# A change to a kernel

A Trainium2 kernel in raw Bass. Each change is traced through the code before it is run; then its result is given, and at the end why.

## The inputs

From the reference program:

~~~python
D_MODEL = 1024
BATCH = 1
SEQ = 512
DEPTH = 1
CHUNK = 64
POOL_GROUPS = 4
POOL_WINDOWS = (2, 4, 8, 16)
POOL_WIDTH = D_MODEL // 2
POOL_GROUP_DIM = POOL_WIDTH // POOL_GROUPS
SB_HEAD_DIM = 64
SB_HEADS = D_MODEL // 128
SB_WIDTH = SB_HEADS * SB_HEAD_DIM
SB_BLOCK = 128
MEM_LEN = 256
X_HEADS = 4
X_HEAD_DIM = D_MODEL // 16
X_WIDTH = X_HEADS * X_HEAD_DIM
N_BRANCHES = 3
D_FF = -(-8 * D_MODEL // (3 * 256)) * 256
RMS_EPS = 1e-6
IN_WIDTH = POOL_WIDTH + 3 * SB_WIDTH + X_WIDTH + N_BRANCHES * D_MODEL
DEPTH_2 = 2
N_MIXERS = 2
N_HGRN_LAYERS = (DEPTH_2 + 1) // 2
N_MLA_LAYERS = DEPTH_2 // 2
HGRN_EXPAND = 128
HGRN_HEADS = D_MODEL // HGRN_EXPAND
HGRN_VDIM = D_MODEL // HGRN_HEADS
HGRN_CHUNK = 64
MLA_HEADS = D_MODEL // 128
MLA_NOPE = 128
MLA_ROPE = 64
MLA_QK_HEAD = MLA_NOPE + MLA_ROPE
MLA_V_HEAD = 128
MLA_Q_LORA = D_MODEL // 4
MLA_KV_LORA = D_MODEL // 4
ROPE_THETA = 10000.0
Q_BLOCK = 128
D_FF_2 = 2816
FFN_CONV = 3
_drawn_inputs = setup_inputs
def setup_inputs(seed=0):
    out = dict(first_inputs(seed))
    for name, value in second_inputs(seed + 1).items():
        if name != "x":
            out[name + "_2"] = value
    return out
def setup_inputs(seed=0):
    import zlib
    import numpy as np
    out = dict(_drawn_inputs(seed))
    spreads = {}
    factors = {'pool_scale': 3.601,
     'norm_mem': 8.0,
     'norm_mix_post': 3.002,
     'norm_ffn_pre': 2.834,
     'norm_ffn_post': 4.221,
     'norm_mix_2': 5.392,
     'norm_ffn_2': 4.335,
     'hgrn_out_norm_2': 7.423,
     'mla_q_a_norm_2': 8.0,
     'mla_kv_a_norm_2': 8.0,
     'mla_q_norm_2': 8.0,
     'mla_k_norm_2': 8.0,
     'ffn_conv_b_2': 8.0}
    for name, (base, spread) in spreads.items():
        noise = np.random.default_rng([zlib.crc32(name.encode()), seed]).standard_normal(out[name].shape)
        drawn = base * np.exp(spread * noise) if base else spread * noise
        out[name] = __import__('jax').numpy.asarray(drawn.astype(out[name].dtype))
    for name, factor in factors.items():
        out[name] = (out[name] * factor).astype(out[name].dtype)
    return out
~~~

## The kernel

This version passes the check below. Parts that the changes do not touch are left out, as marked.

~~~python
from contextlib import ExitStack
import numpy as np
import concourse.bass as bass
from concourse import mybir
P = 128
S = 512
D = 1024
KD = D // P
M = 256
FF = 2816
NFF = FF // P
GROUPS = (12, NFF - 12)
EPS = 1e-6
NEG = -1.0e30
TB = S // P
TILE = S
# ... lines 17 to 24 left out
LEVELS = (64, 32, 16, 8, 4, 2, 1)
ZOFF = (0, 512, 1024, 896)
ZW = 1280
# ... lines 28 to 52 left out
    def mark(self, *event):
        self.n += 1
        assert self.table.setdefault(event, self.n) == self.n, event
        return self.sem, 1
    def at(self, *event):
        return self.sem, self.table[event] if self.counted else 0
class NoInstruction:
    def then_inc(self, sem, by):
        return self
# ... lines 62 to 71 left out
    def wait_ge(self, sem, value):
        if self.real and self.met.get(id(sem), 0) < value:
            self.met[id(sem)] = value
            self.op.wait_ge(sem, value)
# ... lines 76 to 79 left out
class Memory:
# ... lines 81 to 95 left out
        self.rstd = sb("rstd", TILE)
        self.rstd2 = self.big[:, 19 * TILE:20 * TILE]
        self.small = sb("small", 64)
        self.g_bank = ctx.enter_context(nc.psum_tensor("ps_gemm", [P, 4 * 512], F32))
        self.a_bank = ctx.enter_context(nc.psum_tensor("ps_attend", [P, 4 * 512], F32))
        self.T = Signal(sem("s_tensor_done"))
        self.A = Signal(sem("s_scalar_done"))
        self.V = Signal(sem("s_vector_done"))
# ... lines 104 to 117 left out
    def col(self, name, k=0, n=1):
        c = COL[name] + k
        return self.par[:, c:c + n]
    def gb(self, b, w=512, off=0):
        return self.g_bank[:, b * 512 + off:b * 512 + off + w]
    def ab(self, b, w=512, off=0):
        return self.a_bank[:, b * 512 + off:b * 512 + off + w]
    def bank(self, b, w=512):
# ... lines 126 to 152 left out
def unit_of(m, *event):
    return m.U.table[event] - 1
def high_to(m, s, u):
    while s.unit <= min(u, m.n_units - 1):
        high(m, s)
# ... lines 158 to 167 left out
        ins = t.op.matmul(out, m.wh[:, c:c + P], xl, start=False, stop=stop and n == len(pairs) - 1,
                          skip_group_check=True)
# ... lines 170 to 175 left out
        ins = products(m, t, out, base, pairs, start=q == 0, stop=q == 3)
# ... lines 177 to 189 left out
def pe_wide(m, t, kb, events, xh, xl, bank=None, half=()):
    bank = bank or m.gb
# ... lines 192 to 194 left out
        ins = products(m, t, tokens(bank(b), half), base, [(kb, tokens(xh[:, sl], half), tokens(xl[:, sl], half))],
                       start=kb == 0 and half != (1,), stop=kb == KD - 1)
# ... lines 197 to 203 left out
    s.op.activation(out, ps, ACT.Ln, bias=m.col("eps"), scale=1.0 / size).then_inc(*m.A.mark(*event, "ln"))
    s.wait_ge(*m.A.at(*event, "ln"))
    s.op.activation(out, out, ACT.Exp, scale=-0.5).then_inc(*m.A.mark(*event))
def pe_split_sum(m, t, event, out, ones, parts):
    for n, x in enumerate(parts):
        ins = t.op.matmul(out, ones, x, start=n == 0, stop=n == 1, skip_group_check=True)
    ins.then_inc(*m.T.mark(*event))
def act_operand(m, s, stage, j, src, hi, gain, width=TILE):
    s.op.activation(hi, src, ACT.Identity, scale=gain).then_inc(*m.A.mark(stage, "high", j))
    act_square(m, s, stage, j, src, width)
def act_square(m, s, stage, j, src, width=TILE):
# ... lines 215 to 224 left out
def dve_operand(m, v, stage, j, src, hi, lo, gain, width=TILE):
# ... lines 226 to 240 left out
def pe_norm_start(m, t, stage, events):
    if stage == "hgrn":
        t.wait_ge(*m.A.at("ffn0out", "rstd", 1))
    for kb, half in pieces(stage):
# ... lines 245 to 247 left out
        pe_wide(m, t, kb, events, m.nh, m.nl, half=half)
# ... lines 249 to 267 left out
def act_norm_start(m, s, stage, first):
    first = unit_of(m, *first)
    high_to(m, s, first + WIDE + (3 if stage == "ffn0" else 1))
    s.tables(LOGEXP)
    s.wait_ge(*m.T.at(stage, "total"))
    act_rstd(m, s, (stage, "rstd"), m.rstd[:, :], m.ab(3), D)
    if not stage.startswith("ffn"):
        high_to(m, s, first + 2 * WIDE - (stage == "hgrn"))
        s.ahead = True
def dve_scaled(m, v, dst, ps, scale=1.0):
    if scale == 1.0:
# ... lines 279 to 284 stand in the diff
    ins.then_inc(*m.T.mark(*event))
MEMORY_PARTS = ((0, 2), (2, 4), (4, 8))
def memory_part(j):
    return [a <= j < b for a, b in MEMORY_PARTS].index(True)
def memory_tiles(m, j):
    mem = m.big[:, 4 * TILE:8 * TILE]
# ... lines 291 to 296 stand in the diff
        for kb in range(KD):
            if j == 0:
                t.wait_ge(*m.V.at("first", "low"))
                if kb == KD // 2:
                    take_unit(m, t)
            _, hi, lo = memory_tiles(m, kb)
            t.wait_ge(*m.V.at("mem", "low", kb))
            ins = products(m, t, m.ab(j // 2, M, (j % 2) * M), base, [(kb, hi, lo)], start=kb == 0 and j % 2 == 0,
# ... lines 305 to 319 left out
def act_start(m, s):
    def highs(stage, tiles):
        for j in tiles:
            (src, hi, _), gain = start_tile(m, stage, j)
            s.wait_ge(*((m.s_x[j // 2], 16) if stage == "in" else (m.s_mem[memory_part(j)], 16)))
            s.op.activation(hi, src, ACT.Identity, scale=gain).then_inc(*m.A.mark(stage, "high", j))
# ... lines 326 to 333 left out
    for half in range(2):
        sl = slice(half * UNIT // 2, (half + 1) * UNIT // 2)
        ins = s.op.activation(m.wh[:, sl], m.raw[:, sl], ACT.Copy)
        if half == 0:
            ins.then_inc(*m.A.mark("first", "high"))
# ... lines 339 to 352 left out
def dve_start(m, v):
# ... lines 354 to 357 left out
    def weights(units):
        for u in units:
            sl = slice(u % SLOTS * UNIT, (u % SLOTS + 1) * UNIT)
            v.wait_ge(m.s_hi, u + 1)
            v.op.tensor_tensor(m.wl[:, sl], m.raw[:, sl], m.wh[:, sl].bitcast(F32), ALU.subtract).then_inc(m.s_lo, 1)
    def sums(stage, out):
        for j in range(1, KD):
            v.wait_ge(*m.A.at(stage, "square", j))
            if j > 1:
# ... lines 367 to 372 stand in the diff
    lows("mem", range(1))
    sl = slice(UNIT // 2, UNIT)
    v.wait_ge(m.s_hi, 1)
    v.op.tensor_tensor(m.wl[:, sl], m.raw[:, sl], m.wh[:, sl].bitcast(F32), ALU.subtract).then_inc(m.s_lo, 1)
# ... lines 377 to 384 left out
def dve_memory_values(m, v):
    v.wait_ge(*m.A.at("mem", "rstd"))
# ... lines 387 to 393 left out
def act_memory_values(m, s):
    s.wait_ge(*m.T.at("mem", "values"))
    s.op.activation(m.big[:, 4 * M:6 * M], m.ab(2), ACT.Copy).then_inc(*m.A.mark("mem", "values"))
# ... lines 397 to 400 left out
    src, dst = p, a
    for _ in range(g + 1):
        src, dst = dst, (b if dst is a else a)
    return p, a, b, src, dst
def pe_pool(m, t, g):
    bank = pool_bank(g)
    *_, src, _ = pool_tiles(m, g)
    t.wait_ge(*m.V.at("pool", "mixed", g))
    t.op.matmul(m.gb(bank), m.col("w_mix", g * P, P), src, start=True, stop=True).then_inc(*m.T.mark("pool", g))
# ... lines 410 to 413 left out
    s.op.activation(dst, m.gb(pool_bank(g)), ACT.Identity, scale=m.col("pool_scale", g))\
# ... lines 415 to 433 left out
    src, dst = p, a
# ... lines 435 to 441 left out
        src, dst = dst, (b if dst is a else a)
# ... lines 443 to 450 left out
def pe_cross(m, t):
    keys, vals, xq, prob, pt = cross_tiles(m)
    def tile(tb, half):
        bank = pool_bank(tb + 1)
# ... lines 455 to 460 left out
    def scores(tb):
# ... lines 462 to 472 left out
    for tb in range(TB):
# ... lines 474 to 515 left out
def act_cross(m, s):
    _, _, _, prob, pt = cross_tiles(m)
# ... lines 518 to 525 left out
    for tb in range(TB):
# ... lines 527 to 529 left out
        for h in range(4):
            ins = s.op.activation(prob[:, h * M:(h + 1) * M], m.a_bank[:, h * M:(h + 1) * M], ACT.Exp,
                                  bias=nb[:, h:h + 1], scale=0.125, accum_out=sm[:, h:h + 1])
# ... lines 533 to 572 left out
    for tb in range(TB):
# ... lines 574 to 609 left out
        ins = s.op.activation(stick_stacks(m, hh)[1][rows[0 if own else 1], :], q[rows[0], :], ACT.Copy)
# ... lines 611 to 616 left out
        ins = s.op.activation(stick_stacks(m, hh)[0][own, :], k[own, :], ACT.Copy)
# ... lines 618 to 633 left out
        ins = v.op.tensor_tensor(keys[other, :], k[own, :], keys[own, :].bitcast(F32), ALU.subtract)
# ... lines 635 to 656 left out
        ins = t.op.matmul(zb[:, ZOFF[kb]:ZOFF[kb] + P], ident, mask, start=False, stop=False, skip_group_check=True)
# ... lines 658 to 682 left out
    for half in range(2):
# ... lines 684 to 730 left out
    s.op.activation(x, x, ACT.Exp, scale=-1.0).then_inc(*m.A.mark("stick", "exp", i, hh))
    s.wait_ge(*m.A.at("stick", "exp", i, hh))
    s.op.activation(x, x, ACT.Ln, bias=m.col("one")).then_inc(*m.A.mark("stick", "ln", i, hh))
# ... lines 734 to 744 left out
def act_stick(m, s, i):
    vtok = stick_tiles(m)[3]
    keep = [m.rstd2, m.ss[:, :]]
    first = unit_of(m, "stick", "v", i) - 2
# ... lines 749 to 887 left out
def pe_project_mix(m, t):
    hi, lo = m.bigr[:, 0:8 * TILE], m.bigr[:, 8 * TILE:16 * TILE]
# ... lines 890 to 896 left out
    for half in range(2):
# ... lines 898 to 912 left out
def pe_half_total(m, t, stage, half):
    t.wait_ge(*m.V.at(stage, "sum", KD - 1, half))
    pe_sum_over_partitions(m, t, (stage, "total", half), half_total(m, stage, half), tokens(m.ss[:, :], (half,)))
# ... lines 916 to 928 left out
def act_project_mix(m, s):
    first = unit_of(m, "mixed", 0)
# ... lines 931 to 953 left out
    return m.bank(j) if stage == "hgrn" and j >= WIDE else m.big_tile(j)
def act_post_norm(m, s, before, stage, gain):
    late = fourth_unit(m, stage)
    for n, (j, half) in enumerate(pieces(stage)):
        src, hi, _ = residual_tile(m, j)
        s.wait_ge(*m.V.at(stage, "residual", j, *half))
        s.op.activation(tokens(hi, half), tokens(src, half), ACT.Identity, scale=m.col(gain, j))\
# ... lines 961 to 983 left out
def dve_last_branch(m, v, post_gain):
    j, h, f = KD - 1, residual_tile(m, KD - 1)[0], m.big_tile(KD - 1)
    for half in ((0,), (1,)):
        v.op.scalar_tensor_tensor(out=tokens(f, half), in0=last_mixed(m, *half), scalar=m.col(post_gain, j),
                                  in1=tokens(m.rstd2, half), op0=ALU.mult, op1=ALU.mult)\
            .then_inc(*m.V.mark("ffn0", "branch", j, *half))
    v.wait_ge(*m.V.at("ffn0", "branch", j, 1))
    v.op.tensor_tensor(h, h, f, ALU.add).then_inc(*m.V.mark("ffn0", "residual", j))
def dve_post_norm(m, v, before, stage, post_gain, gain):
    todo = pieces(stage)
    def low(j, half):
        if stage == "hgrn" and j >= GPSIMD_LOWS:
            return
        src, hi, lo = (tokens(x, half) for x in residual_tile(m, j))
        v.wait_ge(*m.A.at(*piece_event(stage, "high", j, half)))
        v.op.scalar_tensor_tensor(out=lo, in0=src, scalar=m.col(gain, j), in1=hi.bitcast(F32), op0=ALU.mult,
                                  op1=ALU.subtract).then_inc(*m.V.mark(*piece_event(stage, "low", j, half)))
    if stage == "ffn0":
        low(*todo[0])
    for n, (j, half) in enumerate(todo):
# ... lines 1004 to 1012 left out
    if stage == "ffn0":
        dve_unit_low(m, v, fourth_unit(m, stage))
    if stage == "hgrn":
        for j in range(1, VECTOR_SUMS + 1):
# ... lines 1017 to 1019 left out
            v.op.tensor_tensor(m.ss[:, :], m.ss[:, :], square_place(m, j), ALU.add).then_inc(*m.V.mark(stage, "sum", j))
    else:
        for j in range(1, KD):
            dve_square_sum(m, v, stage, j)
# ... lines 1024 to 1030 stand in the diff
    v.wait_ge(m.s_lo, u)
    v.op.tensor_tensor(m.wl[:, sl], m.raw[:, sl], m.wh[:, sl].bitcast(F32), ALU.subtract).then_inc(m.s_lo, 1)
def ffn_first(n, g, idx, half):
# ... lines 1034 to 1044 left out
def pe_down_bank_free(m, t, n, g, b):
# ... lines 1046 to 1050 left out
    elif g:
        t.wait_ge(*m.A.at(stage, "kept", 0, b))
    else:
        t.wait_ge(*m.A.at(stage, "rstd"))
# ... lines 1055 to 1113 left out
def act_ffn(m, s, n):
# ... lines 1115 to 1119 left out
    for g, count in enumerate(GROUPS):
        s.tables(SILU)
        for idx in range(count):
            for half in range(2):
                y, c = ffn_y(m, n, idx, half), 22 * half + tile0 + idx
                s.wait_ge(*m.V.at(stage, "scaled", g, idx, half))
                if n:
# ... lines 1127 to 1130 left out
                    s.op.activation(y, m.sq_tile(half), ACT.Identity, bias=m.col(f"conv_b{n - 1}", c),
                                    scale=m.col(f"conv_w{n - 1}", 88 + c)).then_inc(*m.A.mark(stage, "tap2", g, idx, half))
# ... lines 1133 to 1148 left out
        for j in range(KD):
            if n == 0 and g == 0:
                s.wait_ge(*ffn_out(m, stage, g, j))
                s.op.activation(m.big_tile(j), m.bank(j), ACT.Copy).then_inc(*m.A.mark(stage, "kept", g, j))
# ... lines 1153 to 1161 left out
            elif n == 1 and g:
                h, hi, _ = residual_tile(m, j)
# ... lines 1164 to 1167 left out
        for half in range(2):
            act_half_rstd(m, s, "ffn0out", half)
def dve_ffn(m, v, n):
# ... lines 1171 to 1175 left out
    for g, count in enumerate(GROUPS):
        for idx in range(count):
# ... lines 1178 to 1180 left out
            for half in range(2):
# ... lines 1182 to 1185 left out
                if n:
# ... lines 1187 to 1191 left out
                    v.op.scalar_tensor_tensor(out=y[:, 2:S], in0=u[:, 0:S - 2], scalar=w(0), in1=y[:, 2:S], op0=ALU.mult,
                                              op1=ALU.add).then_inc(*m.V.mark(stage, "tap0", g, idx, half))
# ... lines 1194 to 1196 left out
            hi, lo = ffn_operand(m, idx)
            v.wait_ge(*m.A.at(stage, "high", g, idx))
            v.op.tensor_tensor(lo, x, hi.bitcast(F32), ALU.subtract).then_inc(*m.V.mark(stage, "low", g, idx))
        if n == 1 and g == 0:
            dve_rope(m, v)
        for j in range(KD):
            f, (h, _, _) = m.big_tile(j), residual_tile(m, j)
            if n == 0 and g:
                out = branch_tile(m, "hgrn", j)
                v.wait_ge(*ffn_out(m, stage, g, j))
                v.wait_ge(*m.A.at(stage, "kept", 0, KD - 1))
                if j < KD - 1:
                    v.op.tensor_tensor(out, f, m.bank(j), ALU.add).then_inc(*m.V.mark(stage, "kept", g, j))
# ... lines 1210 to 1215 left out
            elif n:
# ... lines 1217 to 1219 left out
                v.op.tensor_tensor(h, h, m.bank(j), ALU.add).then_inc(*m.V.mark(stage, "residual", g, j))
        tile0 += count
def dve_last_kept(m, v):
    f, ps = m.big_tile(KD - 1), m.bank(KD - 1)
    for half in range(2):
        out = tokens(ps, (half,))
        v.op.tensor_tensor(out, tokens(f, (half,)), out, ALU.add).then_inc(*m.V.mark("ffn0", "kept", 1, KD - 1, half))
        if half == 0:
            dve_square_sum(m, v, "ffn0out", KD - 2)
            dve_half_sum(m, v, "ffn0out", 0)
# ... lines 1230 to 1237 stand in the diff
    v.op.tensor_tensor(h, h, ps, ALU.add).then_inc(*m.V.mark(stage, "residual", j))
    for k in ((j - 1,) if j < KD - 1 else (j - 1, j)):
        if k >= 0:
            src, hi, lo = residual_tile(m, k)
            dve_operand(m, v, stage, k, src, hi, lo, m.col(gain, k))
def pe_fourth_tile(m, t, stage, tile, quarters):
# ... lines 1244 to 1246 left out
    ins = products(m, t, m.gb(3), base, pairs, start=not begun, stop=begun)
    if begun:
        ins.then_inc(*m.U.mark(stage, "projected", WIDE))
# ... lines 1250 to 1253 left out
        pe_tile(m, t, (stage, "projected", j), m.gb(j % 4), *rest)
    for j in (4, 5, 6):
        t.wait_ge(*m.V.at(stage, "residual", j))
def act_project_out(m, s, stage, gain):
    first = unit_of(m, stage, "projected", 0)
    for j in range(KD):
        high_to(m, s, first + max(j + 3, 4))
        h, hi, _ = residual_tile(m, j)
# ... lines 1262 to 1266 left out
def dve_raw_bounds(m, v):
    raw = m.col("hgrn_lb", 0, 8)
    v.op.tensor_tensor(m.small[:, 24:32], raw, raw, ALU.subtract).then_inc(*m.V.mark("bounds", "raw"))
# ... lines 1270 to 1312 left out
def pe_attend(m, t, i):
    x = Head(m, i)
    bank = out_bank(m, i)
# ... lines 1316 to 1324 left out
        ins = t.op.matmul(bank[:, (c + 1) * P:(c + 1) * P + b - a], x.vtok[:, c * P:(c + 1) * P], x.cross[:, a:b], start=False,
                          stop=c == 2, skip_group_check=True)
# ... lines 1327 to 1329 left out
def pe_finish(m, t, i):
    hi, lo, ones = head_squares(m)
# ... lines 1332 to 1367 left out
    for kk, qq, out, first in ((kb[:, 0:P], qf[:, P:2 * P], 0, 1), (x.k0, qf[:, 2 * P:3 * P], 128, 0),
                               (x.k0, x.q3, 256, 0), (kb[:, P:2 * P], qf[:, 2 * P:3 * P], 384, 0),
                               (kb[:, P:2 * P], x.q3, 512, 1), (kb[:, 2 * P:3 * P], qf[:, 3 * P:4 * P], 640, 0)):
        ins = t.op.matmul(m.ab(1, P, out), kk, qq, start=bool(first), stop=False, skip_group_check=True)
    ins.then_inc(*m.T.mark("hgrn", "cross", i))
def pe_head(m, t, i):
# ... lines 1374 to 1378 left out
        pe_tile(m, t, ("hgrn", "f", i + 1), f_bank(m, i + 1), m.nh, m.nl)
    def q_tile(quarters):
        t.wait_ge(*(m.A.at("hgrn", "o", i - 1) if i else m.V.at("hgrn", "q", 0)))
        pe_tile(m, t, ("hgrn", "q", i + 1), m.gb(1), m.nh, m.nl, quarters)
# ... lines 1383 to 1385 left out
        pe_tile(m, t, ("hgrn", "g", i), m.gb(3), m.nh, m.nl, quarters)
    def v_tile(quarters):
        t.wait_ge(*m.A.at("hgrn", "vtok", i))
        pe_tile(m, t, ("hgrn", "v", i + 1), m.gb(2), m.nh, m.nl, quarters)
# ... lines 1390 to 1430 left out
    for n in range(4, len(LEVELS)):
# ... lines 1432 to 1434 left out
                pe_project_step(m, t, n - 1)
        elif i:
# ... lines 1437 to 1442 stand in the diff
        t.wait_ge(*m.A.at("hgrn", "o", KD - 2))
        t.wait_ge(*m.A.at("hgrn", "vtok", KD - 1))
    pe_wide(m, t, kb, [("ffn1", "projected", j) for j in range(WIDE)], m.bigr[:, 0:8 * TILE], m.bigr[:, 8 * TILE:16 * TILE])
# ... lines 1446 to 1458 left out
def act_attend(m, s, i):
# ... lines 1460 to 1465 left out
    s.op.activation(x.o, out_bank(m, i), ACT.Copy).then_inc(*m.A.mark("hgrn", "o", i))
    if i < KD - 1:
        s.wait_ge(*m.A.at("hgrn", "head_square", i))
        s.op.activation(head_squares(m)[0], m.ss[:, :], ACT.Copy).then_inc(*m.A.mark("hgrn", "square_high", i))
# ... lines 1470 to 1475 left out
def act_high_out(m, s, i):
    s.wait_ge(*m.V.at("hgrn", "gated", i))
    s.op.activation(m.high_tile(i), Head(m).o, ACT.Copy).then_inc(*m.A.mark("hgrn", "high_out", i))
# ... lines 1479 to 1486 left out
    s.op.activation(tmp, tmp, ACT.Exp, scale=-1.0).then_inc(*m.A.mark("hgrn", "f_exp", i))
    s.wait_ge(*m.A.at("hgrn", "f_exp", i))
    s.op.activation(tmp, tmp, ACT.Ln, bias=m.col("one")).then_inc(*m.A.mark("hgrn", "f_ln", i))
    s.wait_ge(*m.A.at("hgrn", "f_ln", i))
    s.op.activation(tmp, tmp, ACT.Exp, scale=-1.0).then_inc(*m.A.mark("hgrn", "f", i))
# ... lines 1492 to 1499 left out
    s.op.activation(tile, tile, ACT.Silu).then_inc(*m.A.mark("hgrn", what, i))
# ... lines 1501 to 1563 left out
    before = level_before(i, n, 4)
# ... lines 1565 to 1567 left out
    v.op.tensor_tensor(x1, g1, mid, ALU.subtract).then_inc(*m.V.mark("hgrn", "distances", i, n))
# ... lines 1569 to 1574 left out
    v.op.tensor_tensor(xs, xs, left_and_right(x.pair, w), ALU.mult).then_inc(*m.V.mark("hgrn", "factors", i, n))
# ... lines 1576 to 1594 left out
    v.op.tensor_scalar(x.key, x.tmp, -1.0, 1.0, ALU.mult, ALU.add).then_inc(*m.V.mark("hgrn", "key", i))
    v.op.tensor_scalar(x.tmp, x.tmp, 2.0 ** -63, None, ALU.max).then_inc(*m.V.mark("hgrn", "forget", i))
# ... lines 1597 to 1633 left out
    v.op.tensor_tensor(x.o, x.o, x.sg, ALU.mult).then_inc(*m.V.mark("hgrn", "gated", i))
# ... lines 1635 to 1641 left out
    v.op.tensor_tensor(x.qf, x.qs, x.eg, ALU.mult).then_inc(*m.V.mark("hgrn", "qf", i))
    v.wait_ge(*m.A.at("hgrn", "to_end", i))
    v.op.tensor_tensor(x.kb, x.kb, x.key, ALU.mult).then_inc(*m.V.mark("hgrn", "decayed", i))
# ... lines 1645 to 1648 left out
def dve_head_square_low(m, v, i):
    hi, lo, _ = head_squares(m)
# ... lines 1651 to 1653 left out
    v.op.tensor_tensor(lo, m.ss[:, :], hi.bitcast(F32), ALU.subtract).then_inc(*m.V.mark("hgrn", "square_low", i))
# ... lines 1655 to 1731 left out
def dve_rope(m, v):
# ... lines 1733 to 1747 left out
    v.op.tensor_scalar(k, k, magic, None, ALU.subtract).then_inc(*m.V.mark("rope", "reduced", 0))
# ... lines 1749 to 1757 left out
    v.op.tensor_scalar(cos, cos, -2.0, 1.0, ALU.mult, ALU.add).then_inc(*m.V.mark("rope"))
MLA_SIZE = 192
R64 = slice(0, 64)
SOFF = (896, 1024, 512, 0)
class Latent:
    def __init__(self, m, h=0):
        t = m.big_tile
        self.kr, self.krsq, self.krot = t(0), t(1), t(2)
        self.qrr, self.kn, self.krn = t(5 + h % 2), t(7), t(9)
        parts = lambda k: (m.nh[:, k * TILE:(k + 1) * TILE], m.nl[:, k * TILE:(k + 1) * TILE])
        self.q_parts, self.k_parts, self.kr_parts = parts(1 + h % 2), parts(5), parts(6)
# ... lines 1769 to 1774 stand in the diff
        self.squares = [t(5), t(6), t(3), t(4)]
        self.values = [m.rstd2, m.rstd[:, :], t(8), t(10), t(0), t(17), m.sq_tile(1), m.col("scan_keep", 0, S)]
        self.probs = [m.big[:, 12 * TILE + o:12 * TILE + o + w] for o, w in ((0, 128), (128, 256), (384, 384), (768, 512))]
        self.pt = m.big[:, 12 * TILE + ZW:12 * TILE + 2 * ZW]
        self.ident, self.mask = m.nl[:, 0:P], m.nl[:, P:2 * P]
        self.high = lambda k: m.high_tile(k)
        self.low = lambda k: m.high_tile(4 + k)
R128 = slice(64, 128)
def pe_latent(m, t):
    x = Latent(m)
    def total(j, bank, src):
# ... lines 1786 to 1794 left out
def act_latent_rstd(m, s, j, out, bank):
    s.wait_ge(*m.T.at("mla", "total_in", j))
    s.op.activation(out, m.ab(bank), ACT.Ln, bias=m.col("eps2"), scale=1.0 / 256).then_inc(*m.A.mark("mla", "ln_in", j))
    s.wait_ge(*m.A.at("mla", "ln_in", j))
    s.op.activation(out, out, ACT.Exp, scale=-0.5).then_inc(*m.A.mark("mla", "rstd_in", j))
def act_latent(m, s):
    x = Latent(m)
    first = unit_of(m, "mla", "in", 0)
# ... lines 1803 to 1807 left out
    def parts(j):
        s.wait_ge(*m.V.at("mla", "normed_in", j))
        s.op.activation(x.high(j), x.latent[j], ACT.Copy).then_inc(*m.A.mark("mla", "high_in", j))
# ... lines 1811 to 1829 left out
def dve_latent(m, v):
# ... lines 1831 to 1862 left out
    v.wait_ge(*m.A.at("mla", "rstd"))
# ... lines 1864 to 1873 left out
def act_key_rope(m, s):
    x = Latent(m)
    s.wait_ge(*m.T.at("mla", "key_rope"))
    s.op.activation(x.krot, m.gb(3), ACT.Copy).then_inc(*m.A.mark("mla", "key_rope"))
# ... lines 1878 to 1880 left out
def pe_front(m, t, h):
    x = Latent(m)
# ... lines 1883 to 1888 stand in the diff
        else:
            t.wait_ge(*m.V.at("mla", "normed_in", FRONT_BANK[name]))
# ... lines 1891 to 1894 left out
def act_front(m, s, h):
    x = Latent(m, h)
    for name in front_order(h):
        s.wait_ge(*m.U.at("mla", "front", name, h))
        if name == "k":
            if h:
                s.wait_ge(*m.T.at("mla", "total_k", h - 1))
            s.op.activation(x.sqk, m.gb(2), ACT.Square).then_inc(*m.A.mark("mla", "square_k", h))
        elif name == "q":
# ... lines 1904 to 1949 stand in the diff
    x = Latent(m, h)
    s.wait_ge(*m.T.at("mla", "total_k", h))
    s.wait_ge(*(m.V.at("mla", "k_rope", h - 1) if h else m.V.at("mla", "normed_in", 3)))
    act_rstd(m, s, ("mla", "rstd_k", h), x.rk, m.gb(3), MLA_SIZE)
# ... lines 1954 to 1960 stand in the diff
    x = Latent(m, h)
    v.wait_ge(*m.A.at("mla", "rstd_k", h))
    v.op.scalar_tensor_tensor(out=x.kn, in0=m.gb(2), scalar=m.col("g_k", 0), in1=x.rk, op0=ALU.mult, op1=ALU.mult)\
# ... lines 1964 to 1966 left out
    v.op.tensor_tensor(x.krn, x.krot, x.rk, ALU.mult).then_inc(*m.V.mark("mla", "k_rope", h))
def act_rotary_high(m, s, h):
    x = Latent(m, h)
    s.wait_ge(*m.V.at("mla", "r_sum", h))
    if h > 1:
        s.wait_ge(*m.T.at("mla", "scores", h - 2, 1))
    s.op.activation(x.r_stack[R64, :], x.qrr[R64, :], ACT.Copy).then_inc(*m.A.mark("mla", "r_high", h))
def dve_rotary_low(m, v, h):
    x = Latent(m, h)
    v.wait_ge(*m.A.at("mla", "r_high", h))
    v.op.tensor_tensor(x.r_stack[R128, :], x.qrr[R64, :], x.r_stack[R64, :].bitcast(F32), ALU.subtract)\
        .then_inc(*m.V.mark("mla", "r_low", h))
def act_key_high(m, s, h):
    x = Latent(m, h)
    if h:
        s.wait_ge(*m.T.at("mla", "scores", h - 1, 1))
    s.wait_ge(*m.V.at("mla", "normed", h))
# ... lines 1984 to 1994 stand in the diff
    for tb in blocks:
        bank = m.ab(tb)
        if half:
            t.wait_ge(*m.A.at("mla", "values", half - 1, tb))
# ... lines 1999 to 2002 left out
        else:
            t.wait_ge(*m.A.at("mla", "rstd"))
        t.wait_ge(*m.V.at("mla", "low_in", 3))
        for kb in range(2):
            c = base + kb * 4 * P
            hi, lo = (part(2 + kb)[:, tb * P:(tb + 1) * P] for part in (x.high, x.low))
            t.op.matmul(bank, hi, m.wh[:, c:c + 4 * P], start=kb == 0, stop=False, skip_group_check=True)
            t.op.matmul(bank, lo, m.wh[:, c:c + 4 * P], start=False, stop=False, skip_group_check=True)
            ins = t.op.matmul(bank, hi, m.wl[:, c:c + 4 * P], start=False, stop=kb == 1, skip_group_check=True)
        ins.then_inc(*(m.U if tb == TB - 1 else m.T).mark("mla", "values", half, tb))
    if TB - 1 in blocks:
        t.unit += 1
def act_values(m, s, half, blocks):
    x = Latent(m)
    for tb in blocks:
        s.wait_ge(*(m.U if tb == TB - 1 else m.T).at("mla", "values", half, tb))
        s.op.activation(x.values[4 * half + tb], m.ab(tb), ACT.Copy)\
            .then_inc(*m.A.mark("mla", "values", half, tb))
def pe_scores(m, t, h):
    x = Latent(m, h)
# ... lines 2023 to 2029 stand in the diff
    for qb in (3, 2, 0, 1):
        n = (qb + 1) * P
# ... lines 2032 to 2037 stand in the diff
        t.op.matmul(out, q_lo[:, qb * P:n], k_hi[:, 0:n], start=False, stop=False, skip_group_check=True)
        for keys in x.kr_parts:
            t.op.matmul(out, x.r_stack[:, qb * P:n], keys[:, 0:n], start=False, stop=False, skip_group_check=True)
        ins = t.op.matmul(m.ab(0, P, SOFF[qb] + qb * P), x.ident, x.mask, start=False, stop=True, skip_group_check=True)
        if qb != 2:
            ins.then_inc(*m.T.mark("mla", "scores", h, qb))
def act_softmax(m, s, h):
    x = Latent(m, h)
    nb, sm = m.small[:, 4:8], m.small[:, 8:12]
    for qb in (3, 2, 0, 1):
        s.wait_ge(*m.V.at("mla", "bias", h, 0 if qb == 2 else qb))
        if h:
            s.wait_ge(*m.T.at("mla", "probs", h - 1))
        s.op.activation(x.probs[qb], m.ab(0, (qb + 1) * P, SOFF[qb]), ACT.Exp, bias=nb[:, qb:qb + 1],
                        scale=x.rq[:, qb:qb + 1], accum_out=sm[:, qb:qb + 1]).then_inc(*m.A.mark("mla", "exp", h, qb))
def dve_maxima(m, v, h):
    x = Latent(m, h)
    mx, nb = (m.small[:, o:o + TB] for o in (0, 4))
    v.wait_ge(*m.A.at("mla", "rq", h))
    for qb in (3, 2, 0, 1):
        v.wait_ge(*m.T.at("mla", "scores", h, 0 if qb == 2 else qb))
        v.op.tensor_reduce(mx[:, qb:qb + 1], m.ab(0, (qb + 1) * P, SOFF[qb]), AX_X, ALU.max)\
            .then_inc(*m.V.mark("mla", "max", h, qb))
        v.wait_ge(*m.V.at("mla", "max", h, qb))
        v.op.scalar_tensor_tensor(out=nb[:, qb:qb + 1], in0=mx[:, qb:qb + 1], scalar=-1.0, in1=x.rq[:, qb:qb + 1],
                                  op0=ALU.mult, op1=ALU.mult).then_inc(*m.V.mark("mla", "bias", h, qb))
# ... lines 2064 to 2072 left out
def pe_probs(m, t, h):
    x = Latent(m)
    t.wait_ge(*m.V.at("mla", "probs", h))
    for qb in range(TB):
        for kb in range(qb + 1):
            ins = t.op.transpose(m.ab(0, P, ZOFF[kb] + (qb - kb) * P), x.probs[qb][:, kb * P:(kb + 1) * P],
                                 m.col("ident", 0, P))
    ins.then_inc(*m.T.mark("mla", "probs", h))
def act_probs(m, s, h):
    x = Latent(m)
# ... lines 2083 to 2093 stand in the diff
                          start=kb == 0, stop=kb == 3, skip_group_check=True)
    ins.then_inc(*m.T.mark("mla", "out", h))
def act_keep(m, s, h):
    s.wait_ge(*m.T.at("mla", "out", h))
    s.op.activation(m.high_tile(8 + h), m.ab(3), ACT.Copy).then_inc(*m.A.mark("mla", "kept", h))
def dve_keep(m, v, h):
    v.wait_ge(*m.A.at("mla", "kept", h))
    v.op.tensor_tensor(m.high_tile(16 + h), m.ab(3), m.high_tile(8 + h).bitcast(F32), ALU.subtract)\
        .then_inc(*m.V.mark("mla", "kept", h))
# ... lines 2103 to 2109 stand in the diff
def pe_heads(m, t):
    pe_front(m, t, 0)
    pe_key_rope(m, t)
# ... lines 2113 to 2141 left out
def act_heads(m, s):
# ... lines 2143 to 2157 left out
    projected = unit_of(m, "ffn2", "projected", 0)
    for h in range(KD):
        if h + 2 < KD:
            high_to(m, s, unit_of(m, "mla", "front", "r", h + 2))
        act_softmax(m, s, h)
        if h:
            act_keep(m, s, h - 1)
        else:
# ... lines 2166 to 2173 stand in the diff
            act_front(m, s, h + 2)
        if h == KD - 3:
            high_to(m, s, projected + 1)
        act_probs(m, s, h)
        if h == KD - 3:
            high_to(m, s, projected + 2)
        if h + 2 < KD:
            act_stats(m, s, h + 2)
            act_rotary_high(m, s, h + 2)
    act_keep(m, s, KD - 1)
# ... lines 2184 to 2194 stand in the diff
        if h < KD - 1:
            dve_keys(m, v, h + 1)
        dve_softmax(m, v, h)
        if h:
# ... lines 2199 to 2207 stand in the diff
    pe_memory(m, t)
    pe_norm_start(m, t, "in", [("cross", "q", 0), ("cross", "q", 1), ("pool", 0)])
# ... lines 2210 to 2257 left out
def gpsimd_lows(m, g, stage):
    for j in range(GPSIMD_LOWS, KD):
        _, hi, lo = residual_tile(m, j)
        g.wait_ge(*m.A.at(stage, "scaled", j))
        g.op.tensor_tensor(lo, scaled_tile(m, j), hi.bitcast(F32), ALU.subtract).then_inc(*m.G.mark(stage, "low", j))
def gpsimd_program(m, g):
    by_vector = units_by_vector(m)
    g.wait_ge(m.s_lo, START_UNITS)
    for u in range(START_UNITS, m.n_units):
# ... lines 2267 to 2269 left out
        if u == fourth_unit(m, "hgrn"):
            gpsimd_lows(m, g, "hgrn")
        j, w = u % SLOTS, UNIT_S if short_unit(m, u) else UNIT
        a, b = slice(j * UNIT, j * UNIT + w // 2), slice(j * UNIT + w // 2, j * UNIT + w)
# ... lines 2274 to 2280 stand in the diff
        j, w = u % SLOTS, UNIT_S if short_unit(m, u) else UNIT
        short, k = unit_source(m, u)
# ... lines 2283 to 2288 left out
        if u == 0:
            for k, (a, b) in enumerate(MEMORY_PARTS):
# ... lines 2291 to 2299 left out
    for j in range(KD):
        sl = slice(j * TILE, (j + 1) * TILE)
        q.wait_ge(*m.V.at("ffn2", "residual", 1, j))
        q.op.dma_start(m.dram_out[:, sl], m.h[:, sl]).then_inc(m.s_out, 16)
    q.wait_ge(m.s_out, 16 * KD)
def weight_units(w):
# ... lines 2306 to 2351 left out
    values = kv.reshape(-1, KD, 2, P)[:, :, 1].reshape(-1, D)
# ... lines 2353 to 2361 left out
def parameters(w):
# ... lines 2363 to 2388 left out
    levels = [(r // (2 * w) == c // (2 * w)) & (r // w % 2 == 0) & (c // w % 2 == 1) for w in LEVELS]
# ... lines 2390 to 2458 left out
~~~

## The check

Each version is built for the chip and then run in the instruction-level simulator with its race detector on. The run must end, and the outputs must be finite and agree with the reference within bounds. A version can fail by a data race, a semaphore race, a deadlock, NaN or inf, wrong values, a read of memory that it has not written, or a refusal by the build. The simulator fills memory that was never written with NaN and refuses most reads of bytes that still belong to an earlier tile.

## Change 1, to the kernel above

~~~diff
--- before.py
+++ after.py
@@ -279,6 +279,13 @@
         return v.op.tensor_tensor(dst, ps, m.rstd[:, 0:dst.shape[1]], ALU.mult)
     return v.op.scalar_tensor_tensor(out=dst, in0=ps, scalar=scale, in1=m.rstd[:, 0:dst.shape[1]], op0=ALU.mult,
                                      op1=ALU.mult)
+def pe_keep_busy(m, t, bank, widths):
+    for w in widths:
+        t.op.matmul(bank[:, 0:w], m.col("ones", 0, P), m.col("levels", 0, w), start=True, stop=True)
+def pe_first_busy(m, t):
+    t.wait_ge(*m.V.at("first", "zeros"))
+    for w in (512, 512, 512, 256):
+        t.op.matmul(m.gb(3, w), m.rstd[:, 0:P], m.rstd[:, 0:w], start=True, stop=True)
 def pe_to_tokens(m, t, event, bank, src, blocks):
     for b in range(blocks):
         ins = t.op.transpose(bank[:, b * P:(b + 1) * P], src[:, b * P:(b + 1) * P], m.col("ident", 0, P))
@@ -291,6 +298,7 @@
     sl, lo = slice(j * M, (j + 1) * M), slice((KD + j) * M, (KD + j + 1) * M)
     return mem[:, sl], m.bigr[:, sl], m.bigr[:, lo]
 def pe_memory(m, t):
+    pe_first_busy(m, t)
     t.wait_ge(m.s_gains, 16)
     for j in range(4):
         base = take_unit(m, t) if j else 0
@@ -367,6 +375,7 @@
                 v.wait_ge(*m.V.at(stage, "sum", j - 1))
             v.op.tensor_tensor(out, out if j > 1 else start_square(m, stage, 0), start_square(m, stage, j), ALU.add)\
                 .then_inc(*m.V.mark(stage, "sum", j))
+    v.op.memset(m.rstd[:, :], 0.0).then_inc(*m.V.mark("first", "zeros"))
     sl = slice(0, UNIT // 2)
     v.wait_ge(*m.A.at("first", "high"))
     v.op.tensor_tensor(m.wl[:, sl], m.raw[:, sl], m.wh[:, sl].bitcast(F32), ALU.subtract).then_inc(*m.V.mark("first", "low"))
@@ -1024,7 +1033,8 @@
 def fourth_unit(m, stage):
     return unit_of(m, *(("ffn0", "up", 0, 0, 0) if stage == "ffn0" else ("hgrn", "f", 0))) + WIDE
 def units_by_vector(m):
-    return fourth_unit(m, "ffn0"), fourth_unit(m, "hgrn") - 1, unit_of(m, "mla", "values", 1, TB - 1)
+    return (fourth_unit(m, "ffn0"), fourth_unit(m, "hgrn") - 1, unit_of(m, "mla", "values", 1, TB - 1),
+            unit_of(m, "ffn2", "projected", 1))
 def dve_unit_low(m, v, u):
     sl = slice(u % SLOTS * UNIT, (u % SLOTS + 1) * UNIT)
     v.wait_ge(m.s_hi, u + 1)
@@ -1230,8 +1240,12 @@
     dve_half_sum(m, v, "ffn0out", 1)
     dve_unit_low(m, v, fourth_unit(m, "hgrn") - 1)
 def pe_post_ffn(m, t):
-    for half in range(2):
-        pe_half_total(m, t, "ffn0out", half)
+    t.wait_ge(*m.V.at("ffn0", "kept", 1, 1))
+    pe_keep_busy(m, t, m.gb(1), (512, 256))
+    pe_half_total(m, t, "ffn0out", 0)
+    pe_keep_busy(m, t, m.gb(1), (128,))
+    pe_half_total(m, t, "ffn0out", 1)
+    pe_keep_busy(m, t, m.gb(1), (512, 512, 256))
 def dve_residual(m, v, stage, j, ps, out, gain):
     h, _, _ = residual_tile(m, j)
     v.wait_ge(*out)
@@ -1437,6 +1451,8 @@
             v_tile((0, 1) if n == 4 else (n - 3,))
         elif n < 6:
             v_tile((n - 2,))
+        if i == 0 and n in (4, 6):
+            pe_keep_busy(m, t, m.gb(0), (512, 512) if n == 4 else (512, 512, 512))
 def pe_project_step(m, t, kb):
     t.wait_ge(*m.V.at("hgrn", "low_out", kb))
     if kb == 0:
@@ -1769,6 +1785,7 @@
         self.r_stack = m.nh[:, (3 + h % 2) * TILE:(4 + h % 2) * TILE]
         self.rk, self.stack, self.table = t(11), t(17), t(18)
         self.rq = m.small[:, 52 + 4 * (h % 2):56 + 4 * (h % 2)]
+        self.total_q = m.gb(0, TB) if h < 2 else m.ab(3, TB)
         self.factor_q, self.factor_kv = m.rstd2, t(11)
         self.sqq, self.sqk, self.sqr = m.ss[:, :], m.sq_tile(0), self.krsq
         self.latent = [t(12 + k) for k in range(4)]
@@ -1883,6 +1900,8 @@
     for name in front_order(h):
         base = take_unit(m, t)
         blk0 = 2 if name == "k" else 0
+        if h and name == "q":
+            t.wait_ge(*m.V.at("mla", "q_low", h - 1))
         if h:
             t.wait_ge(*{"q": m.A.at("mla", "rq", h - 1), "r": m.V.at("mla", "rotated", h - 1),
                         "k": m.V.at("mla", "normed", h - 1)}[name])
@@ -1904,46 +1923,48 @@
             if h:
                 s.wait_ge(*m.T.at("mla", "total_q", h - 1))
             s.op.activation(x.sqq, m.gb(0), ACT.Square).then_inc(*m.A.mark("mla", "square_q", h))
-            if h > 1:
-                s.wait_ge(*m.T.at("mla", "scores", h - 2, 1))
-            s.op.activation(x.q_parts[0], m.gb(0), ACT.Identity, scale=m.col("g_q", 0)).then_inc(*m.A.mark("mla", "q", h))
         else:
             if h:
                 s.wait_ge(*m.V.at("mla", "sum_q", h - 1))
             s.op.activation(x.sqr[R128, :], m.gb(1)[R128, :], ACT.Square).then_inc(*m.A.mark("mla", "square_r", h))
+    if h > 1:
+        s.wait_ge(*m.T.at("mla", "scores", h - 2, 1))
+    s.op.activation(x.q_parts[0], m.gb(0), ACT.Identity, scale=m.col("g_q", 0)).then_inc(*m.A.mark("mla", "q", h))
+def dve_sum_k(m, v, h):
+    x = Latent(m, h)
+    v.wait_ge(*m.A.at("mla", "square_k", h))
+    v.wait_ge(*m.A.at("mla", "square_kr"))
+    v.op.tensor_tensor(x.sqk[R64, :], x.sqk[R64, :], x.krsq[R64, :], ALU.add).then_inc(*m.V.mark("mla", "sum_k", h))
+def dve_sum_q(m, v, h):
+    x = Latent(m, h)
+    v.wait_ge(*m.A.at("mla", "square_r", h))
+    v.wait_ge(*m.A.at("mla", "square_q", h))
+    v.op.tensor_tensor(x.sqq[R128, :], x.sqq[R128, :], x.sqr[R128, :], ALU.add).then_inc(*m.V.mark("mla", "sum_q", h))
 def dve_front(m, v, h):
     x = Latent(m, h)
-    def sum_k():
-        v.wait_ge(*m.A.at("mla", "square_k", h))
-        v.wait_ge(*m.A.at("mla", "square_kr"))
-        v.op.tensor_tensor(x.sqk[R64, :], x.sqk[R64, :], x.krsq[R64, :], ALU.add).then_inc(*m.V.mark("mla", "sum_k", h))
-    if h:
-        sum_k()
     hi, lo = x.q_parts
     v.wait_ge(*m.A.at("mla", "q", h))
     v.op.scalar_tensor_tensor(out=lo, in0=m.gb(0), scalar=m.col("g_q", 0), in1=hi.bitcast(F32), op0=ALU.mult,
                               op1=ALU.subtract).then_inc(*m.V.mark("mla", "q_low", h))
-    v.wait_ge(*m.A.at("mla", "square_r", h))
-    v.wait_ge(*m.A.at("mla", "square_q", h))
-    v.op.tensor_tensor(x.sqq[R128, :], x.sqq[R128, :], x.sqr[R128, :], ALU.add).then_inc(*m.V.mark("mla", "sum_q", h))
     if h == 0:
         v.wait_ge(*m.V.at("rope"))
     v.op.scalar_tensor_tensor(out=x.qrr, in0=m.gb(1), scalar=m.col("g_q", 1), in1=x.table, op0=ALU.mult, op1=ALU.mult)\
         .then_inc(*m.V.mark("mla", "rotated", h))
     v.wait_ge(*m.V.at("mla", "rotated", h))
     v.op.tensor_tensor(x.qrr[R64, :], x.qrr[R64, :], x.qrr[R128, :], ALU.add).then_inc(*m.V.mark("mla", "r_sum", h))
-    if h == 0:
-        sum_k()
 def pe_stats(m, t, h):
     x = Latent(m)
     t.wait_ge(*m.V.at("mla", "sum_k", h))
     t.wait_ge(*(m.A.at("mla", "rstd_k", h - 1) if h else m.A.at("mla", "key_rope")))
     pe_sum_over_partitions(m, t, ("mla", "total_k", h), m.gb(3), x.sqk)
     t.wait_ge(*m.V.at("mla", "sum_q", h))
-    t.wait_ge(*m.V.at("mla", "q_low", h))
+    if h < 2:
+        t.wait_ge(*m.V.at("mla", "q_low", h))
+    else:
+        t.wait_ge(*(m.V.at("mla", "kept", h - 3) if h > 2 else m.A.at("mla", "values", 1, TB - 1)))
     for tb in range(TB):
         for o in range(0, P, 32):
-            ins = t.op.matmul(m.gb(0, 1, tb)[o:o + 32, :], x.sqq[:, tb * P + o:tb * P + o + 32], m.col("ones"), start=tb == 0,
+            ins = t.op.matmul(x.total_q[o:o + 32, tb:tb + 1], x.sqq[:, tb * P + o:tb * P + o + 32], m.col("ones"), start=tb == 0,
                               stop=tb == TB - 1, skip_group_check=True)
     ins.then_inc(*m.T.mark("mla", "total_q", h))
 def act_stats(m, s, h):
@@ -1954,7 +1975,7 @@
     s.wait_ge(*m.T.at("mla", "total_q", h))
     if h > 1:
         s.wait_ge(*m.A.at("mla", "exp", h - 2, 1))
-    s.op.activation(x.rq, m.gb(0, TB), ACT.Ln, bias=m.col("eps192")).then_inc(*m.A.mark("mla", "ln_q", h))
+    s.op.activation(x.rq, x.total_q, ACT.Ln, bias=m.col("eps192")).then_inc(*m.A.mark("mla", "ln_q", h))
     s.wait_ge(*m.A.at("mla", "ln_q", h))
     s.op.activation(x.rq, x.rq, ACT.Exp, scale=-0.5).then_inc(*m.A.mark("mla", "rq", h))
 def dve_keys(m, v, h):
@@ -1984,11 +2005,11 @@
     s.op.activation(x.k_parts[0], x.kn, ACT.Copy).then_inc(*m.A.mark("mla", "k_high", h, 0))
     s.wait_ge(*m.V.at("mla", "k_rope", h))
     s.op.activation(x.kr_parts[0], x.krn, ACT.Copy).then_inc(*m.A.mark("mla", "k_high", h, 1))
-def dve_key_low(m, v, h):
+def dve_key_low(m, v, h, n):
     x = Latent(m, h)
-    for n, (src, (hi, lo)) in enumerate(((x.kn, x.k_parts), (x.krn, x.kr_parts))):
-        v.wait_ge(*m.A.at("mla", "k_high", h, n))
-        v.op.tensor_tensor(lo, src, hi.bitcast(F32), ALU.subtract).then_inc(*m.V.mark("mla", "k_low", h, n))
+    src, (hi, lo) = ((x.kn, x.k_parts), (x.krn, x.kr_parts))[n]
+    v.wait_ge(*m.A.at("mla", "k_high", h, n))
+    v.op.tensor_tensor(lo, src, hi.bitcast(F32), ALU.subtract).then_inc(*m.V.mark("mla", "k_low", h, n))
 def pe_values(m, t, half, blocks):
     x = Latent(m)
     base = take_unit(m, t)
@@ -2023,7 +2044,7 @@
     t.wait_ge(*m.V.at("mla", "k_low", h, 1))
     t.wait_ge(*m.V.at("mla", "r_low", h))
     if h:
-        t.wait_ge(*m.A.at("mla", "pt", h - 1))
+        t.wait_ge(*m.A.at("mla", "pt_first", h - 1))
     else:
         t.wait_ge(*m.A.at("mla", "values", 1, 1))
         t.wait_ge(*m.A.at("mla", "matrices"))
@@ -2032,6 +2053,8 @@
         out = m.ab(0, n, SOFF[qb])
         if h == 0 and qb == 1:
             t.wait_ge(*m.A.at("mla", "values", 1, TB - 2))
+        if h and qb == 2:
+            t.wait_ge(*m.A.at("mla", "pt", h - 1))
         (q_hi, q_lo), (k_hi, k_lo) = x.q_parts, x.k_parts
         t.op.matmul(out, q_hi[:, qb * P:n], k_hi[:, 0:n], start=qb != 0, stop=False, skip_group_check=True)
         t.op.matmul(out, q_hi[:, qb * P:n], k_lo[:, 0:n], start=False, stop=False, skip_group_check=True)
@@ -2083,11 +2106,14 @@
     s.wait_ge(*m.T.at("mla", "probs", h))
     if h:
         s.wait_ge(*m.T.at("mla", "out", h - 1))
-    s.op.activation(x.pt, m.ab(0, ZW), ACT.Copy).then_inc(*m.A.mark("mla", "pt", h))
+    s.op.activation(x.pt[:, 0:512], m.ab(0, 512), ACT.Copy).then_inc(*m.A.mark("mla", "pt_first", h))
+    s.op.activation(x.pt[:, 512:ZW], m.ab(0, ZW - 512, 512), ACT.Copy).then_inc(*m.A.mark("mla", "pt", h))
 def pe_out(m, t, h):
     x = Latent(m)
     t.wait_ge(*m.A.at("mla", "pt", h))
     t.wait_ge(*(m.V.at("mla", "kept", h - 1) if h else m.A.at("mla", "values", 1, TB - 1)))
+    if h + 2 < KD:
+        t.wait_ge(*m.A.at("mla", "rq", h + 2))
     for kb in range(TB):
         w = S - kb * P
         ins = t.op.matmul(m.ab(3, w, kb * P), x.values[4 * (h // 4) + kb][:, h % 4 * P:(h % 4 + 1) * P], x.pt[:, ZOFF[kb]:ZOFF[kb] + w],
@@ -2103,7 +2129,8 @@
 def pe_latent_step(m, t, kb):
     t.wait_ge(*m.V.at("mla", "kept", kb))
     if kb == 0:
-        t.wait_ge(*m.A.at("mla", "rq", KD - 1))
+        t.wait_ge(*m.V.at("mla", "q_low", KD - 1))
+        t.wait_ge(*m.V.at("mla", "rotated", KD - 1))
         t.wait_ge(*m.V.at("mla", "normed", KD - 1))
     pe_wide(m, t, kb, [("ffn2", "projected", j) for j in range(WIDE)], m.bigr[:, 8 * TILE:16 * TILE],
             m.bigr[:, 16 * TILE:24 * TILE])
@@ -2166,8 +2193,6 @@
             act_values(m, s, 1, (3,))
         if h < KD - 1:
             act_key_high(m, s, h + 1)
-        if h == KD - 3:
-            high_to(m, s, projected)
         if h == KD - 1:
             high_to(m, s, projected + 3)
         if h + 2 < KD:
@@ -2184,11 +2209,16 @@
     high_to(m, s, unit_of(m, "ffn2", "projected", 2) + 3)
     act_project_out(m, s, "ffn2", "g_ffn2_1")
 def dve_heads(m, v):
+    dve_sum_q(m, v, 0)
     dve_front(m, v, 0)
+    dve_sum_k(m, v, 0)
     dve_keys(m, v, 0)
     dve_rotary_low(m, v, 0)
-    dve_key_low(m, v, 0)
+    dve_key_low(m, v, 0, 0)
+    dve_key_low(m, v, 0, 1)
     dve_unit_low(m, v, unit_of(m, "mla", "values", 1, TB - 1))
+    dve_sum_k(m, v, 1)
+    dve_sum_q(m, v, 1)
     dve_front(m, v, 1)
     for h in range(KD):
         dve_maxima(m, v, h)
@@ -2199,9 +2229,18 @@
             dve_keep(m, v, h - 1)
         if h < KD - 1:
             dve_rotary_low(m, v, h + 1)
-            dve_key_low(m, v, h + 1)
+        if h + 2 < KD:
+            dve_sum_k(m, v, h + 2)
+        if h < KD - 1:
+            dve_key_low(m, v, h + 1, 0)
+        if h + 2 < KD:
+            dve_sum_q(m, v, h + 2)
+        if h < KD - 1:
+            dve_key_low(m, v, h + 1, 1)
         if h + 2 < KD:
             dve_front(m, v, h + 2)
+        if h == KD - 3:
+            dve_unit_low(m, v, unit_of(m, "ffn2", "projected", 1))
     dve_keep(m, v, KD - 1)
     dve_project_out(m, v, "ffn2", "g_ffn2_1")
 def tensor_program(m, t):
@@ -2274,7 +2313,7 @@
         g.wait_ge(m.s_hi, u + 1)
         g.op.tensor_tensor(m.wl[:, a], m.raw[:, a], m.wh[:, a].bitcast(F32), ALU.subtract)
         g.op.tensor_tensor(m.wl[:, b], m.raw[:, b], m.wh[:, b].bitcast(F32), ALU.subtract).then_inc(m.s_lo, 1)
-INPUT_BEHIND = {3: (0,), 6: (1,), 7: (2,), 8: (3,)}
+INPUT_BEHIND = {3: (0,), 4: (1,), 7: (2,), 8: (3,)}
 def sync_program(m, q):
     q.op.dma_start(m.par[:, 0:FIRST_COLS], m.dram_par[:, 0:FIRST_COLS]).then_inc(m.s_gains, 16)
     for u in range(m.n_units):
~~~

### Trace

1. The hunks in order.
   - `pe_keep_busy` and `pe_first_busy` are new. The second writes `gb(3)` from `m.rstd`, and the call is put at the head of `pe_memory`.
   - A `memset` of `m.rstd` to 0.0 is added in `dve_start`.
   - `units_by_vector` gains one unit, with a matching `dve_unit_low` at h == KD - 3.
   - `pe_post_ffn` and the level loop of head 0 gain dummy matmuls into `gb(1)` and `gb(0)`.
   - `Latent` gains `total_q`: `gb(0)` for h < 2, `ab(3)` otherwise.
   - `pe_front` gains a `q_low` wait. `act_front` moves the q high copy to its end. `dve_front` loses its sums to `dve_sum_k` and `dve_sum_q`.
   - `pe_stats` and `act_stats` move to `x.total_q`, and the `q_low` wait is kept only for h < 2.
   - `dve_key_low` is split by n. The `pt` copy is split in two, with `pt_first`. `pe_out` waits on `rq` of h + 2.
   - `pe_latent_step` changes its waits, one `high_to` goes, `dve_heads` is reordered, and `INPUT_BEHIND` moves one entry from 6 to 4.

2. Start. `v.op.memset(m.rstd[:, :], 0.0)` marks `first/zeros`, and the PE waits for it before reading `m.rstd[:, 0:P]`. Widths 512, 512, 512 and 256 fit the 2 KiB bank. The later ScalarE write of the `in` rstd follows a tensor total issued after these matmuls, and the Trainium skill's TensorE page has matmuls completing in program order. The printed side of this closes.

3. `pe_post_ffn`. The dummies write `gb(1)` after `V.at("ffn0", "kept", 1, 1)`, the last VectorE read of bank 1 if `bank(1)` is `gb(1)`. The bodies of `bank` and `half_total` are left out. `gb(0)` in head 0 likewise depends on the left-out `f_bank`. Neither place gives a finding.

4. The `pt` split. `pt_first` reads columns 0:512 (bank 0). `pt` reads `m.ab(0, 768, 512)`, columns 512:1280, which is bank 1 and half of bank 2. `pe_scores` starts with qb = 3 at SOFF 0, columns 0:512, behind `pt_first`. Then qb = 2 at 512:896 waits for `pt`, qb = 0 is 896:1024 and qb = 1 is 1024:1280. Each write stands behind its reader, so this closes.

5. `dve_front` without its sums. Is `gb(1)` still ordered between ScalarE's `square_r` read and VectorE's `rotated` read? `dve_sum_q` waits for `square_r` and precedes `dve_front` for h = 0, for 1, and for h + 2 in the loop. VectorE's queue is FIFO, so the read follows. Closed by `dve_sum_q(m, v, h + 2)`.

6. Does the new VectorE order close a cycle? In trip 0, `sum_q(2)` stands before `key_low(1, 1)`, which `scores(1)` needs. `square_q(2)` needs the PE's `front` for h = 2. `scores(1)` in the old code waited for `pt(0)`, which ScalarE issues after `act_front(2)`. The PE therefore issues front 2 before scores 1, and no cycle appears. `pe_out(h)` waiting on `rq` of h + 2 needs `pe_stats(h + 2)` issued before it; the order in `pe_heads` is left out.

7. Now `total_q`, with both sides traced for h = 0, 2 and 7. The definition is `self.total_q = m.gb(0, TB) if h < 2 else m.ab(3, TB)`, where h is the constructor's argument and defaults to 0. `act_stats` has `x = Latent(m, h)`: h = 0 gives `gb(0)`, h = 2 and h = 7 give `ab(3)`. `pe_stats` has the unchanged line `x = Latent(m)`, so its object has h = 0 whatever head is passed. Its `x.total_q[o:o + 32, tb:tb + 1]` is in `gb(0)` for h = 0, for 2 and for 7. The function's own h only selects the wait.

8. What guards that write at h = 2? The old line `t.wait_ge(*m.V.at("mla", "q_low", h))` now stands under `if h < 2`. The else branch waits for `A.at("mla", "values", 1, TB - 1)`, which concerns `ab(3)`. The other waits are `sum_k(2)`, `rstd_k(1)` and `sum_q(2)`.
   Besides ScalarE's `square_q`, the readers of `gb(0)` for head 2 are ScalarE's `act(x.q_parts[0], m.gb(0), Identity)`, marked `q`, and VectorE's `q_low`, `in0=m.gb(0)`. `sum_q(2)` needs `square_r(2)` and `square_q(2)`, both of which ScalarE issues before `q(2)`. On VectorE the order is `sum_q(2)`, then `key_low(1, 1)`, then `dve_front(2)` with `q_low(2)`. So `sum_q(2)` implies neither read.

9. Could a left-out PE position supply the order? If `pe_scores(1)` came before `pe_stats(2)`, its wait on `pt_first(0)` would cover ScalarE's `q(2)` read. It waits only for `k_low(1, 1)` on VectorE, still before `q_low(2)`. `pe_front(3)` does wait for `q_low(2)`, but its q unit also waits for `rq(2)`, which needs `total_q(2)`. It must therefore follow `pe_stats(2)`. Nothing printed orders VectorE's `q_low(2)` read before the PE's sixteen matmuls into `gb(0)`.

10. The accesses share bank 0 of `ps_gemm`, columns 0:4, on all four quadrants: same bytes, PE write against VectorE read, and against ScalarE too if stats come before scores. The Trainium skill's PSUM page says different engines on one bank and quadrant must be guarded by a semaphore, and that they collide otherwise.

11. The second effect is on values. ScalarE's `Ln` for h = 2 reads `ab(3, TB)`, where the PE left the last `values` block rather than a sum of squares. Those numbers can be negative, so `rq(2)` could be NaN or merely wrong. For h > 2 it reads an old head output.

12. The remaining hunks. `unit_of(m, "ffn2", "projected", 1)` is listed for VectorE and served in trip h = 5, after `high_to(projected + 1)` or `+ 2` on ScalarE. `pe_latent_step` takes `q_low`, `rotated` and `normed` of head 7, which cover `gb(0)`, `gb(1)` and `gb(2)`. Neither adds an earlier fault.

13. Ranking. The unordered PE write to `gb(0)` at head 2 exists on every schedule, because no semaphore chain covers `q_low(2)`. The stale `ab(3)` read follows from the same line and would give NaN or wrong values, but only after `total_q(2)` is signalled. With the race detector on, the race should be reported first.

Verdict before the run: it fails with a data race (chance of passing: 3 in 100).

### Result

The version failed with a data race.

~~~text
PsumBankConflict: PSUM bank conflict (core 0): PE WRITE(ps_gemm) and the earlier DVE READ(ps_gemm) both use PSUM bank 0, partitions 0-31, and nothing orders them: the earlier instruction is DVE instruction #1148 and engine PE is only synchronized with DVE instructions through #1146.
Prior Instruction I-6628 : DVE TensorScalarPtr wait:S[s_scalar_done]>=648 out=[dt.float32r@normed_low_set+512:[[4096, 128], [1, 512]]] in=[dt.float32@ps_gemm_set:[[2048, 128], [1, 512]], dt.float32@parameters_set+346:[[3392, 128], [1, 1]], dt.float32@normed_high_set+512:[[4096, 128], [1, 512]]] op0=AluOpType.mult reverse0=False op1=AluOpType.subtract reverse1=False apply_transpose=False is_tensor_scalar_addr=False is_scalar_tensor_tensor=True is_tensor_tensor_scan=False negate_second_output=False  update:S[s_vector_done]++1
Current Instruction I-15645 :  PE Matmult wait:S[s_scalar_done]>=642 out=[dt.float32@ps_gemm_set:[[2048, 32], [1, 1]]] in=[dt.float32@parameters_set+17:[[3392, 128], [1, 1]], dt.float32@sum_of_squares_set:[[512, 128], [1, 32]]] start_tensor_calc=True stop_tensor_calc=False tile_size=(128, 32) tile_position=(0, 0) 
~~~

## Trying a fix

Steps 7 to 9 found it. The DVE read #1148 is `q_low(2)`; the PE is synchronized through #1146, `sum_q(2)`. The output `ps_gemm_set` is `gb(0)`, from `Latent(m)` in `pe_stats`. A repair can pass h, so that writer, waits and reader name `ab(3)`.

~~~diff
--- before.py
+++ after.py
@@ -1954,5 +1954,5 @@
     v.op.tensor_tensor(x.qrr[R64, :], x.qrr[R64, :], x.qrr[R128, :], ALU.add).then_inc(*m.V.mark("mla", "r_sum", h))
 def pe_stats(m, t, h):
-    x = Latent(m)
+    x = Latent(m, h)
     t.wait_ge(*m.V.at("mla", "sum_k", h))
     t.wait_ge(*(m.A.at("mla", "rstd_k", h - 1) if h else m.A.at("mla", "key_rope")))
~~~

From head 2 on, the PE writes the totals into `ab(3)`, where `act_stats` reads them. The wait on `values` or `kept` of h - 3 frees that bank, and `pe_out` waits for `rq` of h + 2 before it overwrites it. The operands `sqk` and `sqq` do not depend on h. The remaining risk is the left-out order in `pe_heads`, or a fault in an earlier-unreached hunk such as the new vector unit; both look small. Chance of passing: 88 in 100.

The patched version failed with a data race.

~~~text
RaceCondition: Serialization hazard (Vector (DVE) instruction with SBUF inputs in different quadrants then Vector (DVE) read through the second SBUF read interface): the earlier instruction is DVE instruction #1270 and engine DVE is only synchronized with DVE instructions through #1269 when the current instruction issues; the earlier instruction's two SBUF tensor inputs start in different quadrants (groups of 32 partitions), the current one has two SBUF tensor inputs or may run in a two-port perf mode (trn2: and reads a quadrant of the earlier one's second input), and the engine does not wait until it is empty before any instruction after the earlier one, the current one included: it can hang.
Earlier instruction:
[cut]
~~~

### A second try, on top of the first

The `gb(0)` race no longer shows, so the first cause held; another fault now shows. The message is cut before naming its instructions, but says that DVE #1270 has SBUF inputs in different quadrants and that DVE is synchronized through #1269. The fit is `r_sum(7)`: its inputs `x.qrr[R64, :]` and `x.qrr[R128, :]` start at partitions 0 and 64, and it waits for `rotated(7)`, just before it. The change puts `dve_unit_low` directly behind `dve_front(m, v, 7)`. Its tensors start at partition 0, as the first input and output of `r_sum` do, so it is not held; its second input covers partition 64 onward. It waits for `s_hi` and `s_lo` only. A repair has to wait for `r_sum(7)`. Behind other `r_sum` instructions, `dve_maxima` reads PSUM and then waits for its own `max`, and `sum_k(0)` reads only partitions 0 to 63.

~~~diff
--- before.py
+++ after.py
@@ -2241,4 +2241,5 @@
             dve_front(m, v, h + 2)
         if h == KD - 3:
+            v.wait_ge(*m.V.at("mla", "r_sum", h + 2))
             dve_unit_low(m, v, unit_of(m, "ffn2", "projected", 1))
     dve_keep(m, v, KD - 1)
~~~

At h = KD - 3 the wait names `r_sum` of head 7, the instruction just issued on the same queue, so it must complete before the subtraction starts and the pair is no longer exposed. The wait cannot deadlock, because nothing later on VectorE is needed for that count, and no event is added or renumbered. What remains is a later fault in the moved weight unit or in the left-out lines that this stop hid; that risk is small. Chance of passing: 87 in 100.

The patched version passed the check.

The pass confirms both patches: neither the `gb(0)` race nor the `r_sum(7)` hazard shows. The added wait cures the second fault: VectorE has finished `r_sum(7)` before the new `dve_unit_low` starts. It gives up only the overlap of those two instructions, and no line of the change. The second try's "has to wait" is too strict: an explicit DRAIN or a held instruction between the two would also end the exposure. The cut message names neither instruction, so `r_sum(7)` was inferred from the code; the pass with a wait on that event alone bears it out. Hunks that no run tested alone stay unproven, and the patched version was not run on a chip.

## Why change 1 failed

Two rules decide. The Trainium skill's PSUM page asks for a semaphore wherever two engines use one bank and quadrant; before the change, the unconditional `q_low` wait in `pe_stats` gave it. Its VectorE page gives the hang that the second run warned of; before the change, `dve_maxima(6)` followed `r_sum(7)`, read PSUM and waited for its own `max`. A chip is exposed to both, and `Ln` would read `ab(3)` without the sum.

The trace in hindsight. Steps 7 to 9 decided the first fault. Its message settles the opening of step 9: the PE had waited for `s_scalar_done` up to 642 only, while `q_low(2)` waited for 648, so `pt_first(0)` had not been awaited and `pe_stats(2)` likely precedes `pe_scores(1)`. Steps 3 and 6 leave points to left-out lines; the passing run shows no fault there. Step 11 was never run by itself, and the patched version lacks that mismatch. Step 12 weighed the new `dve_unit_low` against ScalarE only and did not look at the VectorE instruction in front of it; the second run showed that omission as a fault.

To carry over. When a buffer becomes a per-head attribute of an object and the old bank's wait is narrowed to some heads, check that the writer and the reader get the same bank for every head, a default argument included, before trusting the new wait. When an instruction is put into VectorE's queue, check it also against each earlier VectorE instruction whose two SBUF inputs start in different quadrants, unless a wait on that instruction, a DRAIN or a held instruction comes between.
